# A change to a kernel

A Trainium2 kernel in Tile. Each change is traced through the code before it is run; then its result is given, and at the end why.

## The inputs

From the reference program:

~~~python
D_MODEL = 1024
BATCH = 1
SEQ = 1024
DEPTH = 1
FOURIER_GROUPS = 4
FOURIER_GROUP_DIM = 128
D_FOURIER = FOURIER_GROUPS * FOURIER_GROUP_DIM
D_CONV = D_MODEL
CONV_WIDTH = 3
N_BRANCHES = 2
D_IN_PROJ = D_FOURIER + 3 * D_CONV + N_BRANCHES * D_MODEL
N_EXPERTS = 16
EC_CAPACITY = 2
D_EXPERT = 2048
N_MOD = 6
RMS_EPS = 1e-6
kernel_name = "hybrid_fourier_shortconv_ecmoe_block"
_drawn_inputs = setup_inputs
def setup_inputs(seed: int = 0) -> dict:
    key = jax.random.key(seed)
    ks = jax.random.split(key, 20)
    f32 = jnp.float32
    nrm = lambda k, shape, scale: (jax.random.normal(k, shape, f32) * scale).astype(f32)
    D = D_MODEL
    return {
        "x": nrm(ks[0], (BATCH, SEQ, D), 1.0),
        "c": nrm(ks[1], (BATCH, D), 1.0),
        "w_ada": nrm(ks[2], (DEPTH, D, N_MOD * D), 0.5 * D ** -0.5),
        "b_ada": nrm(ks[3], (DEPTH, N_MOD * D), 0.02),
        "g_norm_mix": 1.0 + nrm(ks[4], (DEPTH, D), 0.02),
        "w_in": nrm(ks[5], (DEPTH, D, D_IN_PROJ), D ** -0.5),
        "b_gate": nrm(ks[6], (DEPTH, N_BRANCHES * D), 0.02),
        "w_fourier": nrm(ks[7], (DEPTH, D_FOURIER, D), D_FOURIER ** -0.5),
        "w_conv": nrm(ks[8], (DEPTH, CONV_WIDTH, D_CONV), CONV_WIDTH ** -0.5),
        "w_conv_out": nrm(ks[9], (DEPTH, D_CONV, D), D_CONV ** -0.5),
        "w_o": nrm(ks[10], (DEPTH, D, D), D ** -0.5),
        "g_norm_moe": 1.0 + nrm(ks[11], (DEPTH, D), 0.02),
        "w_router": nrm(ks[12], (DEPTH, D, N_EXPERTS), D ** -0.5),
        "b_router": nrm(ks[13], (DEPTH, N_EXPERTS), 0.01),
        "w_gate_e": nrm(ks[14], (DEPTH, N_EXPERTS, D, D_EXPERT), D ** -0.5),
        "w_up_e": nrm(ks[15], (DEPTH, N_EXPERTS, D, D_EXPERT), D ** -0.5),
        "w_down_e": nrm(ks[16], (DEPTH, N_EXPERTS, D_EXPERT, D), D_EXPERT ** -0.5),
        "g_final": 1.0 + nrm(ks[17], (D,), 0.02),
    }
def setup_inputs(seed=0):
    import zlib
    import numpy as np
    out = dict(_drawn_inputs(seed))
    spreads = {}
    factors = {'b_ada': 2.846,
     'g_norm_mix': 7.05,
     'b_gate': 8.0,
     'g_norm_moe': 53.294,
     'b_router': 64.0,
     'g_final': 8.56,
     'w_fourier': 3.914}
    for name, (base, spread) in spreads.items():
        noise = np.random.default_rng([zlib.crc32(name.encode()), seed]).standard_normal(out[name].shape)
        drawn = base * np.exp(spread * noise) if base else spread * noise
        out[name] = __import__('jax').numpy.asarray(drawn.astype(out[name].dtype))
    for name, factor in factors.items():
        out[name] = (out[name] * factor).astype(out[name].dtype)
    return out
~~~

## The kernel

This version passes the check below. Parts that the changes do not touch are left out, as marked.

~~~python
import numpy as np
import concourse.bass as bass
import concourse.tile as tile
from concourse import mybir
F32 = mybir.dt.float32
F32R = mybir.dt.float32r
BF16 = mybir.dt.bfloat16
I32 = mybir.dt.int32
AF = mybir.ActivationFunctionType
OP = mybir.AluOpType
AX = mybir.AxisListType
PSUM = bass.MemoryType.PSUM
P = 128
D = 1024
S = 1024
KD = D // P
ST = S // P
NE = 16
DE = 2048
EPS = 1e-6
CAP = 2 * S // NE
STEPS0 = [(32 * i, 32) for i in range(6)]
STEPS1 = [(192 + 4 * i, 4) for i in range(15)]
NJS = 192 + 60
NRA, NRB, NRC, NWO = 9, 5, 3, 6
NWS = 3
NSH = 7
FIN = ((7, 0), (7, 2), (6, 4), (2, 6))
def host_tables():
    f = {}
    p = np.arange(P)
    f["ident"] = np.eye(P)
    f["ones"] = np.ones((P, P))
    f["tri"] = (p[:, None] < p[None, :]).astype(np.float64)
    f["slot"] = np.broadcast_to(p[None, :] - 999.0, (P, P))
    f["tok"] = np.stack([np.broadcast_to(np.arange(ST)[None, :], (P, ST)),
                         np.broadcast_to(p[:, None], (P, ST))], 2).reshape(P, 2 * ST)
    f["neghalf"] = np.full((P, 2), -0.5)
    f["nmask"] = np.where(p % 64, 1.0, 0.0)[:, None]
    f["alts"] = np.stack([(-1.0) ** p, np.zeros(P)], 1)
    f["one2"] = np.broadcast_to(np.array([[1.0, 0.0]]), (P, 2))
    f["altk"] = np.broadcast_to(((-1.0) ** np.arange(512))[None, :], (P, 512))
    c = np.arange(P)[:, None]
    nrm = 1.0 / np.sqrt(1024.0 * 128.0)
    m = np.arange(66)[None, :]
    ang = 2 * np.pi * ((c * m) % 128) / 128
    f["dfte"] = np.where(m <= 64, np.cos(ang), 0.0) * nrm
    f["dfto"] = (np.sin(ang) * nrm)[:, 0:64]
    seg, col, parts = {}, 0, []
    for k, v in f.items():
        seg[k] = (col, col + v.shape[1])
        col += v.shape[1]
        parts.append(np.asarray(v, np.float32))
    s = np.arange(512)[:, None]
    k = np.arange(512)[None, :]
    ang = 2 * np.pi * ((s * k) % 1024) / 1024
    idx = np.zeros((P, 4), np.int64)
    r = np.arange(64)
    for pr in range(2):
        for h in range(2):
            g = 2 * pr + h
            idx[64 * h + r, 2 * pr] = g * 128 + r
            idx[64 * h + r, 2 * pr + 1] = g * 128 + (128 - r) % 128
    js = [np.arange(1 << b) << (30 - b * (i + 1)) for b, n in ((5, 6), (2, 15)) for i in range(n)]
    idx = np.concatenate([idx, np.broadcast_to(np.concatenate(js)[None, :], (P, NJS))], 1)
    return (seg, np.ascontiguousarray(np.concatenate(parts, 1)),
            np.cos(ang).astype(np.float32), np.sin(ang).astype(np.float32),
            np.ascontiguousarray(idx.astype(np.int32)))
SEG, TF, TCOS, TSIN, TIDX = host_tables()
class Block:
    def __init__(self, tc, io, out, dbg=None):
        self.tc = tc
        self.nc = tc.nc
        self.io = io
        self.out = out
        self.dbg = dbg or {}
    def split(self, hi, lo, src):
        self.nc.scalar.activation(hi, src, AF.Copy)
        self.nc.vector.tensor_tensor(lo, src, hi, op=OP.subtract)
    def seg(self, name):
        a, b = SEG[name]
        return self.io["tf"][:, a:b]
    def mm3(self, outs, lhs, rhs, first=True, last=True):
        nc = self.nc
        lh, ll = lhs
        for n, o in enumerate(outs):
            rh, rl = rhs[n]
            nc.tensor.matmul(o, lhsT=lh, rhs=rh, start=first, stop=False)
        for n, o in enumerate(outs):
            rh, rl = rhs[n]
            nc.tensor.matmul(o, lhsT=lh, rhs=rl, start=False, stop=False)
        for n, o in enumerate(outs):
            rh, rl = rhs[n]
            nc.tensor.matmul(o, lhsT=ll, rhs=rh, start=False, stop=last)
    def ramp(self, pool, tmp):
        nc = self.nc
        io = self.io
        b = self.B
        hf = pool.tile([P, KD, 512], F32, name="hf")
        hg = pool.tile([P, 4, 512], F32, name="hg")
        A = self.cpool.tile([P, KD], F32, name="scale")
        B = self.cpool.tile([P, KD], F32, name="shift")
        def load_x(t):
            x = tmp.tile([P, D], F32, name="x", bufs=4)
            nc.sync.dma_start(out=x, in_=io["x"][0, t * P:(t + 1) * P, :])
            return x
        def norm(x):
            sq = tmp.tile([P, D], BF16, name="sq")
            ss = pool.tile([P, 1], F32, name="ss", bufs=4)
            nc.scalar.activation(sq, x, AF.Square, accum_out=ss)
            rs = self.rstd(pool, ss, "x")
            d = pool.tile([P, P], F32, name="diag", bufs=4)
            nc.vector.tensor_scalar(d, self.ident, rs, None, op0=OP.mult)
            return x, d
        def turn(xs, k):
            ps = self.pss.tile([P, 512], F32, name="sm")
            for i, (x, d) in enumerate(xs):
                nc.tensor.matmul(ps[:, i * P:(i + 1) * P], lhsT=x[:, k * P:(k + 1) * P], rhs=d, start=True, stop=True)
            return ps
        def load_ada(h):
            ws = []
            for k in range(KD):
                w = self.ld.tile([P, 2, 512], F32, name="ld")
                nc.sync.dma_start(out=w, in_=io["w_ada"][0, k * P:(k + 1) * P, 0:2048]
                                  .rearrange("p (a h n) -> p h a n", a=2, h=2)[:, h])
                yield w
        def ada(h):
            acc = tmp.tile([P, 2, 512], F32, name="acc", bufs=2)
            for k, w in enumerate(load_ada(h)):
                if k == 0:
                    nc.vector.tensor_scalar(acc, w, self.cact[:, 0:1], None, op0=OP.mult)
                else:
                    nc.vector.scalar_tensor_tensor(acc, in0=w, scalar=self.cact[:, k:k + 1], in1=acc,
                                                   op0=OP.mult, op1=OP.add)
            return acc
        def modulation(h, acc):
            ps = self.pss.tile([P, 512], F32, name="sm")
            for a in range(2):
                for j in range(4):
                    nc.tensor.matmul(ps[:, 4 * a + j:4 * a + j + 1], lhsT=acc[:, a, j * P:(j + 1) * P],
                                     rhs=self.ones[:, 0:1], start=True, stop=True)
            hs = slice(4 * h, 4 * h + 4)
            nc.vector.tensor_tensor(B[:, hs], ps[:, 0:4], self.bada[:, hs], op=OP.add)
            nc.vector.tensor_tensor(A[:, hs], ps[:, 4:8], self.bada[:, 8 + 4 * h:12 + 4 * h], op=OP.add)
            nc.vector.scalar_tensor_tensor(A[:, hs], in0=A[:, hs], scalar=1.0, in1=self.gmix[:, hs],
                                           op0=OP.add, op1=OP.mult)
        def shape(h, k, q):
            if k % 2:
                nc.scalar.activation(h, h, AF.Identity, scale=A[:, k:k + 1], bias=B[:, k:k + 1])
                nc.scalar.activation(q[0][:, k % 4, :], h, AF.Copy)
            else:
                nc.scalar.activation(q[0][:, k % 4, :], h, AF.Identity, scale=A[:, k:k + 1], bias=B[:, k:k + 1])
                nc.vector.tensor_scalar(h, h, A[:, k:k + 1], B[:, k:k + 1], op0=OP.mult, op1=OP.add)
            nc.vector.tensor_tensor(q[1][:, k % 4, :], h, q[0][:, k % 4, :], op=OP.subtract)
        def halfprod(ps, w, q, first):
            for k in range(4):
                for i, (x, y) in enumerate(((w[0], q[0]), (w[0], q[1]), (w[1], q[0]))):
                    nc.tensor.matmul(ps, lhsT=x[:, k, :], rhs=y[:, k, :], start=first and k == 0 and i == 0,
                                     stop=not first and k == 3 and i == 2)
        def split_w(i, h, a):
            hi = self.wsp.tile([P, 4, P], F32R, name="wh")
            lo = self.wsp.tile([P, 4, P], F32R, name="wl")
            self.split(hi, lo, self.wpair[i][h][:, :, a * P:a * P + P])
            return hi, lo
# ... lines 165 to 179 left out
        pn = [[self.pab.tile([P, 512], F32, name=n) for n in ("pa", "pb", "pc")] for _ in range(2)]
# ... lines 181 to 196 left out
        for k in range(4):
            t1 = self.wsum.tile([P, 512], F32, name="s")
# ... lines 199 to 203 left out
        for k in range(4, 8):
            h22 = pool.tile([P, 512], F32, name="h22")
# ... lines 206 to 216 left out
        pn = [self.pab.tile([P, 512], F32, name=n) for n in ("pa", "pb")]
# ... lines 218 to 222 left out
    def sums(self, hf, hg):
        nc = self.nc
        b = self.B
        for k in range(4):
            t3 = hg[:, k, :]
            self.split(b["t3"][0][:, k, :], b["t3"][1][:, k, :], t3)
            nc.vector.tensor_tensor(hf[:, k, :], t3, hf[:, k, :], op=OP.add)
            self.split(b["t2"][0][:, k, :], b["t2"][1][:, k, :], hf[:, k, :])
            nc.vector.tensor_tensor(hf[:, k + 4, :], hf[:, k + 4, :], hf[:, k, :], op=OP.subtract)
            self.split(b["t4"][0][:, k, :], b["t4"][1][:, k, :], hf[:, k + 4, :])
    def load_pair(self, i, halves=(0, 1)):
        if i >= len(self.pairs):
            return
        nc = self.nc
        c0 = self.pairs[i]
        r = self.wpair.setdefault(i, {})
        for h in halves:
            if h not in r:
                r[h] = self.ld.tile([P, 4, 256], F32, name="ld")
                nc.sync.dma_start(out=r[h], in_=self.io["w_in"][0, 512 * h:512 * h + 512, c0:c0 + 256]
                                  .rearrange("(k p) n -> p k n", p=P))
    def split_pair(self, i):
        nc = self.nc
        self.load_pair(i)
        r = self.wpair.pop(i)
        r0, r1 = r[0], r[1]
        a11, a21, a12, a22 = r0[:, :, 0:P], r0[:, :, P:256], r1[:, :, 0:P], r1[:, :, P:256]
        def sp(x):
            hi = self.wsp.tile([P, 4, P], F32R, name="wh")
            lo = self.wsp.tile([P, 4, P], F32R, name="wl")
            self.split(hi, lo, x)
            return hi, lo
        def tt(x, y, op):
            o = self.wsum.tile([P, 4, P], F32, name="s")
            nc.vector.tensor_tensor(o, x, y, op=op)
            return o
# ... lines 259 to 266 left out
        yield sp(a22)
    def prod(self, o, a, b, first, last):
        nc = self.nc
        for k in range(4):
            for i, (x, y) in enumerate(((a[0], b[0]), (a[0], b[1]), (a[1], b[0]))):
                nc.tensor.matmul(o, lhsT=x[:, k, :], rhs=y[:, k, :], start=first and k == 0 and i == 0,
                                 stop=last and k == 3 and i == 2, skip_group_check=True)
    def project(self, i, c12, c21, c22):
        nc = self.nc
        w = self.split_pair(i)
        B = self.B
        pa = self.pab.tile([P, 512], F32, name="pa")
        pb = self.pab.tile([P, 512], F32, name="pb")
        pc = self.pab.tile([P, 512], F32, name="pc")
        p1 = self.p15.tile([P, 512], F32, name="p1")
        p5 = self.p15.tile([P, 512], F32, name="p5")
# ... lines 283 to 299 left out
    def fold_u(self, g, p0, p1):
        nc = self.nc
        u1 = self.p15.tile([P, 512], F32, name=("p1", "p5")[g % 2])
        nc.scalar.activation(u1, p1, AF.Copy)
        eo = self.ld.tile([P, D], F32, name="ld")
        nc.vector.tensor_copy(eo[:, 0:1], p0[:, 0:1])
        nc.vector.memset(eo[:, 512:513], 0.0)
        nc.vector.tensor_tensor(eo[:, 1:512], p0[:, 1:512], u1[:, 511:0:-1], op=OP.add)
        nc.vector.tensor_tensor(eo[:, 513:1024], p0[:, 1:512], u1[:, 511:0:-1], op=OP.subtract)
        nc.vector.tensor_copy(self.u512[:, g:g + 1], u1[:, 0:1])
        nc.gpsimd.dma_start(out=self.eo_d[g * P:(g + 1) * P, :], in_=eo)
    def ada_rest(self, pool, q):
        nc = self.nc
        io = self.io
        acc = pool.tile([P, D], F32, name="acc")
# ... lines 315 to 317 left out
        for k in range(KD):
            w = self.ld.tile([P, D], F32, name="ld")
# ... lines 320 to 323 left out
        row = pool.tile([1, D], F32, name="acc")
        for i in range(2):
            ps = self.pss.tile([P, 512], F32, name="sm")
            nc.tensor.matmul(ps[0:1, :], lhsT=self.ones[:, 0:1], rhs=acc[:, i * 512:i * 512 + 512],
                             start=True, stop=True)
            nc.scalar.activation(row[:, i * 512:(i + 1) * 512], ps[0:1, :], AF.Copy)
        nc.gpsimd.dma_start(out=self.mod_d[0:1, q * D:(q + 1) * D], in_=row)
    def conv(self, pool, n, i):
        nc = self.nc
        def pair(i, t, o=0):
            return self.project(i, t[:, 0, 512 + o:1024 + o], t[:, 1, o:512 + o], t[:, 1, 512 + o:1024 + o])
        v = pool.tile([P, 2, S], F32, name="q", bufs=2)
        pa = pair(i, v)
        nc.scalar.activation(v[:, 0, 0:512], pa, AF.Copy)
        cv = pool.tile([P, 2, S + 2], F32, name="cv")
# ... lines 339 to 344 left out
        t = pool.tile([P, 2, S], F32, name="q", bufs=2)
# ... lines 346 to 352 left out
        b = pool.tile([P, 2, S], F32, name="q", bufs=2)
# ... lines 354 to 356 left out
        nc.vector.tensor_tensor(t[:, 1, :], b[:, 1, :], t[:, 1, :], op=OP.mult)
        nc.gpsimd.dma_start(out=self.cv_d[256 * n:256 * n + 256, :].rearrange("(h p) s -> p h s", p=P), in_=t)
    def gate(self, pool, n, i):
        nc = self.nc
        t = pool.tile([P, 2, S], F32, name="q", bufs=2)
        pa = self.project(i, t[:, 0, 512:1024], t[:, 1, 0:512], t[:, 1, 512:1024])
        nc.scalar.activation(t[:, 0, 0:512], pa, AF.Sigmoid, bias=self.bgate[:, 2 * n:2 * n + 1])
        nc.scalar.activation(t[:, 0, 512:1024], t[:, 0, 512:1024], AF.Sigmoid, bias=self.bgate[:, 2 * n:2 * n + 1])
        nc.scalar.activation(t[:, 1, :], t[:, 1, :], AF.Sigmoid, bias=self.bgate[:, 2 * n + 1:2 * n + 2])
        nc.gpsimd.dma_start(out=self.sg_d[256 * n:256 * n + 256, :].rearrange("(h p) s -> p h s", p=P), in_=t)
    def fourier(self, pool, tmp):
        nc = self.nc
        io = self.io
        a, b = SEG["alts"][0], SEG["altk"][1]
        rf = tmp.tile([P, b - a], F32, name="rf")
        nc.gpsimd.dma_start(out=rf, in_=io["tf"][:, a:b])
        rr = tmp.tile([P, b - a], F32R, name="rr")
        nc.vector.tensor_copy(rr, rf)
        r = {n: rr[:, SEG[n][0] - a:SEG[n][1] - a] for n in ("alts", "one2", "altk")}
        idx = tmp.tile([P, 4], I32, name="fidx")
        nc.gpsimd.dma_start(out=idx, in_=io["ti"][:, 0:4])
        nmask = tmp.tile([P, 1], F32, name="nmask")
        nc.gpsimd.dma_start(out=nmask, in_=self.seg("nmask"))
        eos = []
        raws = {}
        def load_table(n):
            raws[n] = []
            for i in range(2):
                raw = self.ld.tile([P, 2, 512], F32, name="ld")
                nc.sync.dma_start(out=raw, in_=io[n][256 * i:256 * i + 256, :].rearrange("(k p) n -> p k n", p=P))
                raws[n].append(raw)
        for g in range(4):
            eo = self.ld.tile([P, D], F32, name="ld")
            nc.sync.dma_start(out=eo, in_=self.eo_d[g * P:(g + 1) * P, :])
            eos.append(eo)
        load_table("cos")
        vl = tmp.tile([P, 4, 96], F32, name="vl")
        rl = tmp.tile([1, 96], F32, name="rl")
# ... lines 395 to 397 left out
        def table(n):
            hi = pool.tile([P, 4, 512], F32R, name=n + "hi")
            lo = pool.tile([P, 4, 512], F32R, name=n + "lo")
            for i in range(2):
                self.split(hi[:, 2 * i:2 * i + 2, :], lo[:, 2 * i:2 * i + 2, :], raws[n][i])
            tab[n] = (hi, lo)
        pparts, qparts = [], []
        vs = {}
        def channel(g):
            pr, h = g // 2, g % 2
            if h == 0:
                vs[pr] = ([tmp.tile([P, 4, P], F32R, name="ve" + x, bufs=2) for x in "hl"],
                          [tmp.tile([P, 4, P], F32R, name="vo" + x, bufs=2) for x in "hl"],
                          [tmp.tile([1, P], F32R, name="row" + x, bufs=2) for x in "hl"])
# ... lines 412 to 414 left out
            eo = self.psm.tile([P, 2, 4, P], F32, name="mm")
# ... lines 416 to 421 left out
            rw = self.pss.tile([P, 512], F32, name="sm")
# ... lines 423 to 429 left out
        def posq(pr):
            vo = vs[pr][1]
            q = self.psm.tile([P, S], F32, name="mm")[:, 0:512]
            for st in range(4):
                self.mm3([q], (vo[0][:, st, :], vo[1][:, st, :]), [(tab["sin"][0][:, st, :], tab["sin"][1][:, st, :])],
                         first=(st == 0), last=(st == 3))
            qh = pool.tile([P, 512], F32R, name=f"q{pr}h")
            ql = pool.tile([P, 512], F32R, name=f"q{pr}l")
            self.split(qh, ql, q)
            qparts.append((qh, ql))
# ... lines 440 to 452 left out
        vlr = [tmp.tile([P, 4, 96], F32R, name="vl" + x) for x in "hl"]
        rlr = [tmp.tile([1, 96], F32R, name="rl" + x) for x in "hl"]
# ... lines 455 to 461 left out
        wp = [pool.tile([P, 2, D], F32R, name="cos" + x) for x in ("hi", "lo")]
        wm = [pool.tile([P, 2, D], F32R, name="sin" + x) for x in ("hi", "lo")]
        for pr in range(2):
            fb = []
            for i in range(2):
                x = self.ld.tile([P, D], F32, name="ld")
# ... lines 468 to 471 left out
            w = self.ld.tile([P, D], F32, name="ld")
# ... lines 473 to 476 left out
        wl = self.ld.tile([P, D], F32, name="ld")[0:96, :]
# ... lines 478 to 481 left out
        wls = pool.tile([96, D], F32R, name="wls")
# ... lines 483 to 485 left out
    def load_cv(self, k):
        t = self.ld.tile([P, S], F32, name="ld")
        self.nc.sync.dma_start(out=t, in_=self.cv_d[k * P:(k + 1) * P, :])
        self.split(self.chi[:, k, :], self.clo[:, k, :], t)
    def load_wc(self, j):
        if j >= KD or j in self.wc:
            return
        nc = self.nc
        raw = self.ld.tile([P, KD, P], F32, name="ld")
        nc.sync.dma_start(out=raw, in_=self.io["w_conv_out"][0, :, j * P:(j + 1) * P].rearrange("(k p) n -> p k n", p=P))
        hi = self.wsp.tile([P, KD, P], F32R, name="whi")
        lo = self.wsp.tile([P, KD, P], F32R, name="wlo")
        self.split(hi, lo, raw)
        self.wc[j] = (hi, lo)
    def merge(self, j):
# ... lines 501 to 505 left out
        ps = self.psm.tile([P, S], F32, name="mm")
# ... lines 507 to 511 left out
        sb = self.ld.tile([P, S], F32, name="ld")
        nc.sync.dma_start(out=sb, in_=self.sg_d[D + j * P:D + (j + 1) * P, :])
        sa = self.ld.tile([P, S], F32, name="ld")
        nc.sync.dma_start(out=sa, in_=self.sg_d[js, :])
        nc.vector.tensor_tensor(sb, ps, sb, op=OP.mult)
        pq = self.psm.tile([P, 1024], F32, name="mm")
        ny = self.pss.tile([P, 512], F32, name="sm")
# ... lines 519 to 532 left out
    def merge_out(self, pool, j, js, pq, ny, sa, sb):
        nc = self.nc
        qs = pool.tile([P, 512], F32, name="qs")
        nc.scalar.activation(qs, pq[:, 512:1024], AF.Copy)
        ya = pool.tile([P, S], F32, name="ya")
        nc.vector.tensor_tensor(ya[:, 0:512], pq[:, 0:512], qs, op=OP.subtract)
        nc.vector.tensor_copy(ya[:, 512:513], ny[:, 0:1])
        nc.vector.tensor_tensor(ya[:, 1023:512:-1], pq[:, 1:512], qs[:, 1:512], op=OP.add)
        nc.vector.tensor_tensor(ya, ya, sa, op=OP.mult)
        nc.vector.tensor_tensor(ya, ya, sb, op=OP.add)
        nc.gpsimd.dma_start(out=self.z_d[js, :], in_=ya)
        return ya
    def load_wo(self, pool, k):
        raw = pool.tile([P, D], F32, name="ld")
        self.nc.sync.dma_start(out=raw, in_=self.io["w_o"][0, k * P:(k + 1) * P, :])
        self.nc.gpsimd.tensor_tensor(raw, raw, self.gm, op=OP.mult)
        return raw
    def consts(self, pool, tmp):
        nc = self.nc
        self.ident = pool.tile([P, P], F32, name="ident")
        nc.scalar.dma_start(out=self.ident, in_=self.seg("ident"))
        self.vrow = tmp.tile([72, P], F32, name="vrow")
        io = self.io
        r = 0
        for name, n in (("c", 8), ("b_ada", 16), ("b_gate", 16), ("w_conv", 24), ("g_norm_mix", 8)):
# ... lines 558 to 560 left out
            if name == "w_conv":
                src = src[0].rearrange("w (a b) -> (w a) b", b=P)
            else:
                src = src.rearrange("o (a b) -> (o a) b", b=P)
            nc.scalar.dma_start(out=self.vrow[r:r + n, :], in_=src)
            r += n
        ps = self.pss.tile([P, 512], F32, name="sm")
        nc.tensor.transpose(ps[:, 0:72], self.vrow, self.ident[0:72, 0:72])
        self.col = pool.tile([P, 72], F32, name="col")
        nc.vector.tensor_copy(self.col, ps[:, 0:72])
        self.cact = pool.tile([P, 8], F32, name="cact")
# ... lines 572 to 574 left out
        for n in ("ones", "neghalf", "dfte", "dfto"):
            a, b = SEG[n]
            t = pool.tile([P, b - a], F32, name=n)
            nc.scalar.dma_start(out=t, in_=self.seg(n))
            setattr(self, n, t)
    def rstd(self, pool, ss, name):
        nc = self.nc
        n = ss.shape[1]
        ms = pool.tile([P, n], F32, name=name + "ms")
        nc.vector.tensor_scalar(ms, ss, 1.0 / D, EPS, op0=OP.mult, op1=OP.add)
        rs = pool.tile([P, n], F32, name=name + "rs", bufs=2)
        nc.gpsimd.tensor_tensor(rs, ms, self.neghalf[:, 0:n], op=OP.pow)
        return rs
    def posdft(self, pool, v, row, cos, r, m, nm):
        nc = self.nc
        mm = self.psm.tile([P, S], F32, name="mm")
        ps, p5 = mm[:, 0:512], mm[:, 512:1024]
        vh, vl = v
        for st in range(4):
            self.mm3([ps[0:m, :]], (vh[:, st, :], vl[:, st, :]), [(cos[0][:, st, :], cos[1][:, st, :])],
                     first=(st == 0), last=False)
        for i, x in enumerate(row):
            nc.tensor.matmul(ps[0:m, :], lhsT=x, rhs=r["altk"][0:1, :], start=False, stop=(i == 1))
# ... lines 598 to 604 left out
        if nm == "l":
            st = pool.tile([96, 514], F32R, name="lst")
# ... lines 607 to 611 left out
        hi = pool.tile([P, 514], F32R, name=nm + "h")
        lo = pool.tile([P, 514], F32R, name=nm + "l")
# ... lines 614 to 616 left out
    def mix_start(self, pool, wpool, woraw, ya, last):
        nc = self.nc
        io = self.io
        def load_z(t, k1=KD):
            ts = slice(t * P, (t + 1) * P)
            zr = self.ld.tile([P, KD, P], F32, name="ld")
            nc.sync.dma_start(out=zr[:, 0:k1, :], in_=self.z_d[0:k1 * P, ts].rearrange("(k p) s -> p k s", p=P))
            return zr
        def split_z(zr, k1=KD):
            z = [pool.tile([P, KD, P], F32R, name="z" + x, bufs=2) for x in "hl"]
            self.split(z[0][:, 0:k1, :], z[1][:, 0:k1, :], zr[:, 0:k1, :])
            return z
        def split_wo(k):
            self.split(self.wo[0][:, k, :], self.wo[1][:, k, :], woraw[k])
        self.wo = [wpool.tile([P, KD, D], F32R, name="wo" + x) for x in "hl"]
        def fill(k, ya):
            for t in range(2):
                self.split(zs[t][0][:, k, :], zs[t][1][:, k, :], ya[:, t * P:t * P + P])
# ... lines 635 to 637 left out
        for k in range(4):
            split_wo(k)
        ya = last()
        fill(KD - 1, ya)
        for k in range(4, KD):
            split_wo(k)
        self.mixo = (split_z, load_z, zs)
    def mix_out(self, pool):
        nc = self.nc
        io = self.io
        split_z, load_z, zs = self.mixo
        def turn(x2):
            xth = pool.tile([P, KD, P], F32R, name="hth")
            xtl = pool.tile([P, KD, P], F32R, name="htl")
            pt = self.psm.tile([P, KD, P], F32, name="mm")
            for hf in range(2):
                hs = slice(4 * hf, 4 * hf + 4)
                for k in range(4 * hf, 4 * hf + 4):
                    nc.tensor.transpose(pt[:, k, :], x2[:, k * P:(k + 1) * P], self.ident)
                self.split(xth[:, hs, :], xtl[:, hs, :], pt[:, hs, :])
            return xth, xtl
        def logits(t, rs, xth, xtl):
            pl = self.pss.tile([P, 512], F32, name="sm")
            for k in range(KD):
                nc.tensor.matmul(pl[:, 0:2 * NE], lhsT=xth[:, k, :], rhs=wr[:, k, :], start=(k == 0), stop=False,
                                 skip_group_check=True)
                nc.tensor.matmul(pl[:, 0:NE], lhsT=xtl[:, k, :], rhs=wr[:, k, 0:NE], start=False, stop=(k == KD - 1),
                                 skip_group_check=True)
            lg = pool.tile([P, NE], F32, name="lg", bufs=2)
            nc.vector.scalar_tensor_tensor(lg, in0=pl[:, 0:NE], scalar=rs, in1=rb, op0=OP.mult, op1=OP.add)
            nc.vector.scalar_tensor_tensor(lg, in0=pl[:, NE:2 * NE], scalar=rs, in1=lg, op0=OP.mult, op1=OP.add)
            mx = pool.tile([P, 1], F32, name="mx", bufs=2)
            nc.vector.tensor_reduce(mx, lg, axis=AX.X, op=OP.max)
            nc.vector.tensor_scalar(lg, lg, mx, None, op0=OP.subtract)
            se = pool.tile([P, 1], F32, name="se", bufs=2)
# ... lines 673 to 676 left out
        for t in range(ST):
            ts = slice(t * P, (t + 1) * P)
            zh, zl = zs.pop(0)
            x2 = self.ld.tile([P, D], F32, name="ld")
            nc.sync.dma_start(out=x2, in_=io["x"][0, ts, :])
            if t == 0:
                sf = pool.tile([P, D], F32, name="sf")
                nc.sync.dma_start(out=sf, in_=self.mod_d[0:1, 1024:2048].partition_broadcast(P))
                a2 = pool.tile([P, D], F32, name="a2")
                nc.sync.dma_start(out=a2, in_=self.mod_d[0:1, 2048:3072].partition_broadcast(P))
                gn = pool.tile([P, D], F32, name="h2")
                nc.sync.dma_start(out=gn, in_=io["g_norm_moe"].partition_broadcast(P))
                nc.vector.scalar_tensor_tensor(a2, in0=a2, scalar=1.0, in1=gn, op0=OP.add, op1=OP.mult)
            if t == 1:
                vr = pool.tile([24, P], F32, name="vr")
                nc.sync.dma_start(out=vr[0:16, :], in_=self.mod_d[:, 1024:3072].rearrange("o (a b) -> (o a) b", b=P))
                nc.sync.dma_start(out=vr[16:24, :], in_=io["g_norm_moe"].rearrange("o (a b) -> (o a) b", b=P))
                wrf = pool.tile([P, KD, NE], F32, name="wrf")
                nc.sync.dma_start(out=wrf, in_=io["w_router"][0].rearrange("(k p) e -> p k e", p=P))
                rb = pool.tile([P, NE], F32, name="rb")
                nc.sync.dma_start(out=rb, in_=io["b_router"].partition_broadcast(P))
                pv = self.pss.tile([P, 512], F32, name="sm")
                nc.tensor.transpose(pv[:, 0:24], vr, self.ident[0:24, 0:24])
                vc = pool.tile([P, 24], F32, name="vc")
# ... lines 701 to 703 left out
                wsf = pool.tile([P, KD, NE], F32, name="wsf")
                nc.vector.tensor_tensor(wsf, wrf, vc[:, 0:8, None].to_broadcast([P, KD, NE]), op=OP.mult)
                nc.vector.tensor_tensor(wrf, wrf, vc[:, 16:24, None].to_broadcast([P, KD, NE]), op=OP.mult)
                wr = pool.tile([P, KD, 2 * NE], F32R, name="wr")
                self.split(wr[:, :, 0:NE], wr[:, :, NE:], wrf)
                pv = self.pss.tile([P, 512], F32, name="sm")
                for k in range(KD):
                    nc.tensor.matmul(pv[:, 0:NE], lhsT=self.ones, rhs=wsf[:, k, :], start=(k == 0), stop=(k == KD - 1))
                nc.vector.tensor_tensor(rb, rb, pv[:, 0:NE], op=OP.add)
            if 0 < t < ST - 1:
                zs.append(split_z(load_z(t + 1)))
            ps = self.psm.tile([P, D], F32, name="mm")
            for k in range(KD):
                if k == 6 and prev is not None:
                    logits(t - 1, prev[1], *turn(prev[0]))
                self.mm3([ps[:, 0:512], ps[:, 512:1024]], (zh[:, k, :], zl[:, k, :]),
                         [(self.wo[0][:, k, n:n + 512], self.wo[1][:, k, n:n + 512]) for n in (0, 512)],
                         first=(k == 0), last=(k == KD - 1))
            h2 = pool.tile([P, D], F32, name="h2")
            ss = pool.tile([P, 2], F32, name="ss2", bufs=2)
# ... lines 724 to 728 left out
            for i in range(2):
                cs = slice(512 * i, 512 * i + 512)
                nc.scalar.activation(h2[:, cs], x2[:, cs], AF.Square, accum_out=ss[:, i:i + 1])
            eng = nc.sync if t == ST - 1 else nc.gpsimd
            self.afterld = eng.dma_start(out=self.x2_d[ts, :], in_=x2).ins
            nc.vector.tensor_tensor(ss[:, 0:1], ss[:, 0:1], ss[:, 1:2], op=OP.add)
            rs = self.rstd(pool, ss[:, 0:1], "y")
            if t == ST - 1:
                logits(t, rs, *xt)
            for i in range(2):
# ... lines 739 to 741 left out
                nc.vector.tensor_tensor(h2[:, cs], h2[:, cs], sf[:, cs], op=OP.add)
            nc.gpsimd.dma_start(out=self.h2_d[ts, :], in_=h2)
            prev = (x2, rs)
    def router_consts(self, pool):
        nc = self.nc
        self.js = pool.tile([P, NJS], I32, name="js")
        nc.sync.dma_start(out=self.js, in_=self.io["ti"][:, 4:4 + NJS])
        self.pos = pool.tile([P, ST, NE], F32, name="pos")
        self.v5 = pool.tile([P, ST, NE, 5], BF16, name="v5")
        tk = self.tok.rearrange("p (t a) -> p t a", a=2)
        nc.vector.tensor_copy(self.v5[:, :, :, 0:2], tk[:, :, None, :].to_broadcast([P, ST, NE, 2]))
    def weights3(self, pool, e0, e1):
        nc = self.nc
        res = self.prob[:, :, e0:e1]
        for i in range(3):
            dst = self.v5[:, :, e0:e1, 2 + i]
            nc.vector.tensor_copy(dst, res)
            if i < 2:
                nres = pool.tile([P, ST, e1 - e0], F32, name=f"res{i}_{e0}")
                nc.vector.tensor_tensor(nres, res, dst, op=OP.subtract)
                res = nres
    def router(self, pool, e0, e1, steps):
# ... lines 764 to 767 left out
        base = pool.tile([P, ne, 1], F32, name="base" + tg)
        nc.vector.memset(base, 0.0)
        for col, J in steps:
            cand = pool.tile([P, ne, J], I32, name="cand" + tg)
# ... lines 772 to 774 left out
            mask = pool.tile([P, ST, ne, J], BF16, name="mask" + tg)
# ... lines 776 to 778 left out
            ps = self.ptp.tile([P, 512], F32, name="tp")
# ... lines 780 to 783 left out
            ok = pool.tile([P, ne, J], F32, name="ok" + tg)
            nc.vector.scalar_tensor_tensor(ok, in0=ps[:, 0:J * ne].rearrange("p (e j) -> p e j", j=J),
                                           scalar=CAP - 0.5, in1=cf, op0=OP.is_ge, op1=OP.mult)
            base = pool.tile([P, ne, 1], F32, name="base2" + tg)
            nc.vector.tensor_reduce(base, ok, axis=AX.X, op=OP.max)
        ge = pool.tile([P, ST, 2, ne], BF16, name="ge" + tg)
        tb = base.rearrange("p e o -> p o e")
# ... lines 791 to 794 left out
        for d in (1, 2, 4):
            nx = pool.tile([P, ST, 2 * ne], BF16, name=f"ec{d}" + tg)
# ... lines 797 to 800 left out
        ps = self.ptp.tile([P, 512], F32, name="tp")
# ... lines 802 to 805 left out
        pn = self.ptp.tile([P, 512], F32, name="tp")
# ... lines 807 to 809 left out
        ng = pool.tile([P, 1, ne], F32, name="ng" + tg)
        nc.vector.tensor_scalar(ng[:, 0, :], pn[:, 0:ne], -999.0, None, op0=OP.add)
        pos = self.pos[:, :, e0:e1]
        po2 = pool.tile([P, ST, ne], F32, name="po2" + tg)
# ... lines 814 to 817 left out
        self.after = nc.vector.tensor_tensor(pos, pos, po2, op=OP.add).ins
        self.ranked = e1
    def route_rest(self, pool):
        yield from self.router(pool, 1, 2, STEPS0)
        self.weights3(pool, 1, NE)
        yield from self.router(pool, 2, NE, STEPS1)
    def pick(self, pool, e):
        nc = self.nc
        oh = pool.tile([P, ST, P], BF16, name="oh")
        nc.vector.tensor_tensor(oh, self.pos[:, :, e:e + 1].to_broadcast([P, ST, P]),
                                self.slot[:, None, :].to_broadcast([P, ST, P]), op=OP.is_equal)
        ps = self.ptp.tile([P, 512], F32, name="tp")
        for t in range(ST):
            nc.tensor.matmul(ps[:, 0:5], lhsT=oh[:, t, :], rhs=self.v5[:, t, e, :], start=(t == 0), stop=(t == ST - 1))
        idx = pool.tile([P, 1], I32, name="idx", bufs=3)
        r5 = pool.tile([P, 5], F32, name="r5", bufs=2)
        nc.vector.tensor_copy(r5, ps[:, 0:5])
        nc.vector.scalar_tensor_tensor(idx, in0=r5[:, 0:1], scalar=float(P), in1=r5[:, 1:2], op0=OP.mult, op1=OP.add)
        val = pool.tile([P, 1], F32, name="val", bufs=3)
        self.after = nc.vector.tensor_reduce(val, r5[:, 2:5], axis=AX.X, op=OP.add).ins
        xg = pool.tile([P, D], F32, name="xg")
        self.gather = nc.gpsimd.indirect_dma_start(
            out=xg, out_offset=None, in_=self.h2_d, in_offset=bass.IndirectOffsetOnAxis(ap=idx[:, 0:1], axis=0)).ins
        return idx, val, xg
    def turn(self, pool, idx, val, xg):
        nc = self.nc
        xh = pool.tile([P, KD, P], F32R, name="xh")
        xl = pool.tile([P, KD, P], F32R, name="xl")
        for hf in range(2):
            pt = self.ptp.tile([P, 4, P], F32, name="tp")
            for k in range(4):
                nc.tensor.transpose(pt[:, k, :], xg[:, (4 * hf + k) * P:(4 * hf + k + 1) * P], self.ident)
            self.split(xh[:, 4 * hf:4 * hf + 4, :], xl[:, 4 * hf:4 * hf + 4, :], pt)
        return idx, val, xh, xl
    def fetch(self, eng=None):
        eng = eng or self.nc.sync
# ... lines 854 to 858 left out
        raw = p.tile([P, 2048], F32, name="raw")
        assert name or self.scattered
        k = (r1 - r0) // P
        src = self.io[name][0, e] if name else self.x2_d
        eng.dma_start(out=raw.rearrange("p (k n) -> p k n", k=k),
                      in_=src[r0:r1, c0:c1].rearrange("(k p) n -> p k n", p=P))
        self.units.append((None if name else r0 // P, raw))
        self.nfetch += 1
    def unit(self, rows):
        row, raw = self.units.pop(0)
        while row is not None:
            self.rows.append((row, raw))
            row, raw = self.units.pop(0)
        nc = self.nc
        for i in range(2):
            hi = self.wsp.tile([P, 1024], F32R, name="whi")
            lo = self.wsp.tile([P, 1024], F32R, name="wlo")
            src = raw[:, 1024 * i:1024 * i + 1024]
            if self.npop < NWS:
                nc.scalar.activation(hi, src, AF.Copy)
                nc.gpsimd.tensor_tensor(lo, src, hi, op=OP.subtract)
            else:
                self.split(hi, lo, src)
            self.npop += 1
            if i:
                if self.npop <= NWS:
                    with self.tc.issue_after(self.gather):
                        self.fetch(nc.gpsimd)
                else:
                    self.fetch()
            yield hi.rearrange("p (k n) -> p k n", k=rows // 2), lo.rearrange("p (k n) -> p k n", k=rows // 2)
    def expert(self, pool, e, picked, side):
        nc = self.nc
        idx, val, xh, xl = picked
        last = e == NE - 1
        hs = {}
        ht = {}
        self.rows = []
        y = self.py.tile([P, D], F32, name="y")
        def up(fc, name):
            ps = self.pau.tile([P, 512], F32, name=name)
            k = 0
            for b in range(2):
                for j, (wh, wl) in enumerate(self.unit(4)):
                    if j == 0 or self.ranked < 2:
                        next(side, None)
                    for i in range(2):
                        self.mm3x(ps, (xh[:, k, :], xl[:, k, :]), (wh[:, i, :], wl[:, i, :]), k == 0, k == KD - 1)
                        k += 1
            return ps
        def put(fc):
            pt = self.ptp.tile([P, 4, P], F32, name="tp")
            h = hs.pop(fc)
            for i in range(4):
                nc.tensor.transpose(pt[:, i, :], h[:, i * P:(i + 1) * P], self.ident)
            hh = pool.tile([P, 4, P], F32R, name="hth", bufs=2)
            hl = pool.tile([P, 4, P], F32R, name="htl", bufs=2)
            self.split(hh, hl, pt)
            ht[fc] = (hh, hl)
        def down(fc, b):
            for i, (wh, wl) in enumerate(self.unit(2)):
                if i == 0:
                    next(side, None)
                f = 4 * fc + 2 * b + i
                self.mm3([y[:, 0:512], y[:, 512:1024]], [t[:, 2 * b + i, :] for t in ht[fc]],
                         [(wh[:, 0, n:n + 512], wl[:, 0, n:n + 512]) for n in (0, 512)],
                         first=(f == 0), last=(f == 15))
        if last:
            self.gl = pool.tile([P, D], F32, name="ys")
            nc.gpsimd.dma_start(out=self.gl, in_=self.io["g_final"].rearrange("(o d) -> o d", o=1)
                                .partition_broadcast(P))
        for fc in range(4):
            pa = up(fc, "a")
            if fc:
                put(fc - 1)
            pu = up(fc, "u")
            h = pool.tile([P, 512], F32, name="h", bufs=2)
            nc.scalar.activation(h, pa, AF.Silu)
            nc.vector.tensor_tensor(h, pu, h, op=OP.mult)
            hs[fc] = h
            if fc == 1:
                if last:
                    xg = pool.tile([P, D], F32, name="xg")
                    nc.gpsimd.indirect_dma_start(out=xg, out_offset=None, in_=self.x2_d,
                                                 in_offset=bass.IndirectOffsetOnAxis(ap=idx[:, 0:1], axis=0))
                else:
                    while self.ranked < e + 2:
                        next(side, None)
                    with self.tc.issue_after(self.after):
                        nxt = self.pick(pool, e + 1)
            if fc:
                down(fc - 1, 0)
                if fc == 3:
                    put(3)
                down(fc - 1, 1)
        down(3, 0)
        if not last:
            nxt = self.turn(pool, *nxt)
        if not last:
            down(3, 1)
            ys = pool.tile([P, D], F32, name="ys")
            nc.vector.scalar_tensor_tensor(ys, in0=y, scalar=val, in1=self.gf, op0=OP.mult, op1=OP.mult)
            nc.gpsimd.indirect_dma_start(out=self.x2_d, out_offset=bass.IndirectOffsetOnAxis(ap=idx[:, 0:1], axis=0),
                                         in_=ys, in_offset=None, compute_op=OP.add)
            self.scattered = e == NE - 2
            return nxt
        w = list(self.unit(2))
        ends = []
        for r in self.rows:
            ends.append(self.final(pool, *r))
            if len(ends) > 1:
                ends.pop(0)()
        ends.pop(0)()
        ss = pool.tile([P, 2], F32, name="sse")
        for n in range(2):
            cs = slice(512 * n, 512 * n + 512)
            for i, (wh, wl) in enumerate(w):
                self.mm3x(y[:, cs], [t[:, 2 + i, :] for t in ht[3]], (wh[:, 0, cs], wl[:, 0, cs]), False, i == 1)
            h = pool.tile([P, 512], F32, name="h", bufs=2)
            nc.vector.scalar_tensor_tensor(h, in0=y[:, cs], scalar=val, in1=self.gf[:, cs], op0=OP.mult, op1=OP.mult)
            nc.vector.tensor_tensor(xg[:, cs], xg[:, cs], h, op=OP.add)
            nc.scalar.activation(h, xg[:, cs], AF.Square, accum_out=ss[:, n:n + 1])
        nc.vector.tensor_tensor(ss[:, 0:1], ss[:, 0:1], ss[:, 1:2], op=OP.add)
        rs = self.rstd(pool, ss[:, 0:1], "e")
        nc.vector.scalar_tensor_tensor(xg, in0=xg, scalar=rs, in1=self.gl, op0=OP.mult, op1=OP.mult)
        nc.gpsimd.indirect_dma_start(out=self.out[0], out_offset=bass.IndirectOffsetOnAxis(ap=idx[:, 0:1], axis=0),
                                     in_=xg, in_offset=None)
    def mm3x(self, o, lhs, rhs, first, last):
        nc = self.nc
        nc.tensor.matmul(o, lhsT=lhs[0], rhs=rhs[0], start=first, stop=False)
        nc.tensor.matmul(o, lhsT=lhs[1], rhs=rhs[0], start=False, stop=False)
        nc.tensor.matmul(o, lhsT=lhs[0], rhs=rhs[1], start=False, stop=last)
    def final(self, pool, t, x):
        nc = self.nc
        x = x.rearrange("p (a d) -> p a d", a=2)
        ss = pool.tile([P, 2], F32, name="ss3", bufs=2)
        for a in range(2):
            sq = pool.tile([P, D], BF16, name="oh")
            nc.scalar.activation(sq, x[:, a, :], AF.Square, accum_out=ss[:, a:a + 1])
        rs = self.rstd(pool, ss, "f")
        nc.vector.scalar_tensor_tensor(x[:, 0, :], in0=x[:, 0, :], scalar=rs[:, 0:1], in1=self.gl,
                                       op0=OP.mult, op1=OP.mult)
        nc.scalar.activation(x[:, 1, :], x[:, 1, :], AF.Copy, scale=rs[:, 1:2])
        def end():
            nc.gpsimd.tensor_tensor(x[:, 1, :], x[:, 1, :], self.gl, op=OP.mult)
            nc.sync.dma_start(out=self.out[0, t * P:(t + 2) * P, :].rearrange("(a p) d -> p a d", p=P), in_=x)
        return end
    def run(self):
# ... lines 1007 to 1011 left out
        self.mod_d = tc.dram_tile([1, 4096], F32, name="mod_d")
        self.x2_d = tc.dram_tile([S, D], F32, name="x2_d")
        self.h2_d = tc.dram_tile([S, D], F32, name="h2_d")
        def pool(name, side="left", bufs=1, **kw):
            g = tc.tile_pool(name=name, bufs=bufs, side=side, reuse_waits="tile", **kw)
            return g, g.__enter__()
        def close(*gs):
            for g in gs:
                g.__exit__(None, None, None)
        gconst, self.cpool = pool("const")
        self.prob = self.cpool.tile([P, ST, NE], F32, name="prob")
        self.u512 = self.cpool.tile([P, 4], F32, name="u512")
        gpab, self.pab = pool("pab", bufs=2, space=PSUM)
        gpss, self.pss = pool("pss", bufs=2, space=PSUM)
        gld, self.ld = pool("ld", "right", bufs=6)
        gset, bset = pool("bset", "right")
        self.B = {n: [bset.tile([P, 4, 512], F32R, name=n + x) for x in "hl"]
                  for n in ("11", "21", "22", "t1", "t4")}
        gwsp, self.wsp = pool("wsp", bufs=6)
        gwsum, self.wsum = pool("wsum", bufs=3)
        gp15, self.p15 = pool("p15")
# ... lines 1033 to 1037 left out
        gr, r = pool("ramp")
        gr2, r2 = pool("ramp2", "right")
        self.consts(self.cpool, r2)
        hf, hg = self.ramp(r, r2)
        close(gr2)
        gset2, bset2 = pool("bset2", "right")
        for n in ("t2", "t3"):
            self.B[n] = [bset2.tile([P, 4, 512], F32R, name=n + x) for x in "hl"]
# ... lines 1046 to 1050 left out
        for n in range(8):
# ... lines 1052 to 1055 left out
            for _ in range(n % 2):
                for _ in ar:
                    pass
        close(ga, gp15, gwsum, gwsp, gset2, gset, gpss, gpab)
        gpsm, self.psm = pool("psm", bufs=3, space=PSUM)
        gpss, self.pss = pool("pss2", bufs=2, space=PSUM)
        gcv, cv = pool("cvp", "right")
        self.chi = cv.tile([P, KD, S], F32R, name="chi")
        self.clo = cv.tile([P, KD, S], F32R, name="clo")
        gfb, fb = pool("fourb", "right")
        gwsp, self.wsp = pool("wsp2", "right", bufs=2)
        gfa, fa = pool("foura")
        self.wc = {}
        self.fourier(fb, fa)
        close(gfa)
        gm, m = pool("merge")
        gor, wor = pool("worw", bufs=NWO)
        woraw = []
        for j in range(KD):
            mg = self.merge(j)
            if j == 5:
                self.gm = m.tile([P, D], F32, name="gm")
                nc.sync.dma_start(out=self.gm, in_=self.mod_d[0:1, 0:1024].partition_broadcast(P))
                woraw = [self.load_wo(wor, k) for k in range(NWO)]
            if j < KD - 1:
                ya = self.merge_out(m, j, *mg)
        close(gwsp, gfb, gcv)
        gwo, wo = pool("wo", "right")
        gmo, mo = pool("mixo", "right")
        self.ulist = []
        for e in range(NE):
            dn = [("w_down_e", e, 256 * b, 256 * b + 256, 0, D) for b in range(8)]
            for f in range(4):
# ... lines 1089 to 1093 left out
        for i, t in FIN:
            self.ulist.insert(len(self.ulist) - i, (None, NE - 1, P * t, P * t + 256, 0, D))
        self.nfetch, self.npop, self.units = 0, 0, []
        def last():
            return self.merge_out(m, KD - 1, *mg)
        self.mix_start(mo, wo, woraw, ya, last)
        close(gor, gm)
        gc, p = pool("moec")
        self.onesb = p.tile([P, P], BF16, name="onesb")
        nc.vector.memset(self.onesb, 1.0)
        self.trib = p.tile([P, P], BF16, name="trib")
        nc.gpsimd.dma_start(out=self.trib, in_=self.seg("tri"))
        for n in ("slot", "tok"):
            a, b = SEG[n]
            t = p.tile([P, b - a], F32, name=n)
            nc.sync.dma_start(out=t, in_=self.seg(n))
            setattr(self, n, t)
        self.router_consts(p)
        graw, raw = pool("rawa", bufs=NRA)
        self.mix_out(mo)
        self.ring = [raw] * NRA
        for _ in range(NRA):
            self.fetch()
        close(gmo, gwo, gld, gpss, gpsm)
        gptp, self.ptp = pool("ptp", bufs=2, space=PSUM)
        gpau, self.pau = pool("pau", bufs=2, space=PSUM)
        gpy, self.py = pool("py", space=PSUM)
        gwsp, self.wsp = pool("mwsp", "right", bufs=NWS)
        grawb, rawb = pool("rawb", "right", bufs=NRB)
        grawc, rawc = pool("rawc", "right", bufs=NRC)
        self.ring = [raw] * NRA + [rawb] * NRB + [rawc] * NRC
        with tc.issue_after(self.afterld):
            for _ in range(NRB):
                self.fetch()
        gmp, mp = pool("moe")
        self.gf = mp.tile([P, D], F32, name="gf")
        nc.sync.dma_start(out=self.gf, in_=self.mod_d[0:1, 3072:4096].partition_broadcast(P))
        for _ in self.router(mp, 0, 1, STEPS0):
            pass
        with tc.issue_after(self.after):
            self.weights3(mp, 0, 1)
            picked = self.pick(mp, 0)
        with tc.issue_after(self.gather):
            for _ in range(NRC):
                self.fetch(nc.gpsimd)
        with tc.issue_after(self.after):
            side = self.route_rest(mp)
            for _ in range(NSH):
                next(side)
        picked = self.turn(mp, *picked)
        for e in range(NE):
            picked = self.expert(mp, e, picked, side)
        close(grawc, grawb, gwsp, gmp, graw, gc, gpy, gpau, gptp, gconst)
_INS = ["x", "c", "w_ada", "b_ada", "g_norm_mix", "w_in", "b_gate", "w_fourier", "w_conv", "w_conv_out", "w_o",
        "g_norm_moe", "w_router", "b_router", "w_gate_e", "w_up_e", "w_down_e", "g_final"]
_TABLES = {"tf": TF, "cos": TCOS, "sin": TSIN, "ti": TIDX}
def kernel(**inputs):
    import concourse.bacc as bacc
    from concourse.bass_utils import run_bass_kernel_spmd
    nc = bacc.Bacc("TRN2", target_bir_lowering=False, num_devices=1)
    arrays, io = {}, {}
    for name in _INS + list(_TABLES):
        a = np.ascontiguousarray(inputs[name] if name in inputs else _TABLES[name])
        arrays[f"in_{name}_dram"] = a
        io[name] = nc.dram_tensor(f"in_{name}_dram", a.shape, mybir.dt.from_np(a.dtype), kind="ExternalInput").ap()
    out = nc.dram_tensor("out_0_dram", (1, S, D), F32, kind="ExternalOutput").ap()
# ... lines 1160 to 1164 left out
~~~

## The check

Each version is built for the chip and then run in the instruction-level simulator with its race detector on. The run must end, and the outputs must be finite and agree with the reference within bounds. A version can fail by a data race, a semaphore race, a deadlock, NaN or inf, wrong values, a read of memory that it has not written, or a refusal by the build. The simulator fills memory that was never written with NaN and refuses most reads of bytes that still belong to an earlier tile. Tile gives a tile its slot at its first write; tiles of one tag take their slots in the order in which the code first writes them, while other ready work may be reordered; a deadlock over slots is found when the kernel is built.

## Change 1, to the kernel above

~~~diff
--- before.py
+++ after.py
@@ -22,8 +22,8 @@
 STEPS0 = [(32 * i, 32) for i in range(6)]
 STEPS1 = [(192 + 4 * i, 4) for i in range(15)]
 NJS = 192 + 60
-NRA, NRB, NRC, NWO = 9, 5, 3, 6
-NWS = 3
+NRA, NRB, NRC, NWO = 8, 4, 2, 6
+NWS, NWB = 3, 6
 NSH = 7
 FIN = ((7, 0), (7, 2), (6, 4), (2, 6))
 def host_tables():
@@ -905,6 +905,8 @@
                     for i in range(2):
                         self.mm3x(ps, (xh[:, k, :], xl[:, k, :]), (wh[:, i, :], wl[:, i, :]), k == 0, k == KD - 1)
                         k += 1
+                if self.left:
+                    self.left.pop()()
             return ps
         def put(fc):
             pt = self.ptp.tile([P, 4, P], F32, name="tp")
@@ -923,12 +925,12 @@
                 self.mm3([y[:, 0:512], y[:, 512:1024]], [t[:, 2 * b + i, :] for t in ht[fc]],
                          [(wh[:, 0, n:n + 512], wl[:, 0, n:n + 512]) for n in (0, 512)],
                          first=(f == 0), last=(f == 15))
-        if last:
-            self.gl = pool.tile([P, D], F32, name="ys")
-            nc.gpsimd.dma_start(out=self.gl, in_=self.io["g_final"].rearrange("(o d) -> o d", o=1)
-                                .partition_broadcast(P))
         for fc in range(4):
             pa = up(fc, "a")
+            if last and fc == 0:
+                self.gl = pool.tile([P, D], F32, name="ys")
+                nc.gpsimd.dma_start(out=self.gl, in_=self.io["g_final"].rearrange("(o d) -> o d", o=1)
+                                    .partition_broadcast(P))
             if fc:
                 put(fc - 1)
             pu = up(fc, "u")
@@ -956,11 +958,14 @@
             nxt = self.turn(pool, *nxt)
         if not last:
             down(3, 1)
-            ys = pool.tile([P, D], F32, name="ys")
-            nc.vector.scalar_tensor_tensor(ys, in0=y, scalar=val, in1=self.gf, op0=OP.mult, op1=OP.mult)
-            nc.gpsimd.indirect_dma_start(out=self.x2_d, out_offset=bass.IndirectOffsetOnAxis(ap=idx[:, 0:1], axis=0),
-                                         in_=ys, in_offset=None, compute_op=OP.add)
-            self.scattered = e == NE - 2
+            def add():
+                ys = pool.tile([P, D], F32, name="ys")
+                nc.vector.scalar_tensor_tensor(ys, in0=y, scalar=val, in1=self.gf, op0=OP.mult, op1=OP.mult)
+                nc.gpsimd.indirect_dma_start(out=self.x2_d,
+                                             out_offset=bass.IndirectOffsetOnAxis(ap=idx[:, 0:1], axis=0),
+                                             in_=ys, in_offset=None, compute_op=OP.add)
+                self.scattered = e == NE - 2
+            self.left.append(add)
             return nxt
         w = list(self.unit(2))
         ends = []
@@ -1118,7 +1123,7 @@
         gptp, self.ptp = pool("ptp", bufs=2, space=PSUM)
         gpau, self.pau = pool("pau", bufs=2, space=PSUM)
         gpy, self.py = pool("py", space=PSUM)
-        gwsp, self.wsp = pool("mwsp", "right", bufs=NWS)
+        gwsp, self.wsp = pool("mwsp", "right", bufs=NWB)
         grawb, rawb = pool("rawb", "right", bufs=NRB)
         grawc, rawc = pool("rawc", "right", bufs=NRC)
         self.ring = [raw] * NRA + [rawb] * NRB + [rawc] * NRC
@@ -1141,6 +1146,7 @@
             for _ in range(NSH):
                 next(side)
         picked = self.turn(mp, *picked)
+        self.left = []
         for e in range(NE):
             picked = self.expert(mp, e, picked, side)
         close(grawc, grawb, gwsp, gmp, graw, gc, gpy, gpau, gptp, gconst)
~~~

### Trace

1. The diff, hunk by hunk.
 - Constants: `NRA, NRB, NRC` go 9, 5, 3 to 8, 4, 2 (tag "raw" in pools rawa, rawb, rawc). `NWS` stays 3 and `NWB = 6` is new.
 - `up`: after each `b`, `self.left.pop()()` runs if the list holds something.
 - `expert`: the load of `self.gl` (tag "ys") moves from before the `fc` loop to after `up(0, "a")`.
 - `expert` tail: the `ys` multiply, the accumulating scatter into `x2_d` and `self.scattered` go into a closure `add`, appended to `self.left`.
 - `run`: pool mwsp gets `bufs=NWB`, and `self.left = []` is set before the expert loop.

2. Space. One "raw" tile is 2048 × 4 = 8192 bytes per partition. One `whi` or `wlo` tile is 1024 × 4 = 4096 bytes.
 - Before: 17 × 8192 + 2 × 3 × 4096 = 139264 + 24576 = 163840.
 - After: 14 × 8192 + 2 × 6 × 4096 = 114688 + 49152 = 163840.
 - The left stack loses 8192 bytes (rawa). The right stack gains 24576 − 8192 − 8192 = 8192.
 - The expert-phase sum is unchanged. During `mix_out` only rawa is open of these, and it is smaller. No space is lost.

3. Placement. The right stack used to put mwsp (24 KiB) over the bytes of ld (6 × 4 KiB), and rawb and rawc (64 KiB) over wo (2 × 8 × 1024 × 4 = 64 KiB). Now mwsp reaches 24 KiB into wo, and rawc ends 8 KiB into mixo. Could an early fetch overwrite or wait in a circle?
 - The pools carry `reuse_waits="tile"`, so a first write waits for the old tiles' accessors.
 - The rawc fetches are issued on gpsimd under `issue_after(self.gather)`. That gather reads `h2_d`, whose stores come from mixo's `h2` tiles.
 - Every mixo instruction precedes these fetches in the code and needs nothing from them, so the waits point backwards only.

4. Ring arithmetic. The head of `fetch` is left out (lines 854 to 858). The printed callers fill 8, then 4, then 2, and `self.ring = [raw] * NRA + [rawb] * NRB + [rawc] * NRC` has the same order and length 14. Each weight unit calls `self.fetch()` at `i == 1`, after both halves of its raw tile have been read by the splits. Unit 0 frees a raw slot and calls for index 14; unit 13 frees a rawc slot and calls for 27. The demand keeps one period.

5. `NWS` in `unit`. `if self.npop < NWS` selects the gpsimd subtraction for halves 0, 1, 2, and `self.npop <= NWS` holds at `i == 1` only for unit 0, with npop 2. The constant remains 3, so both are as before. Only the depth of `whi` and `wlo` grows, and more slots cannot create a slot wait.

6. The assertion `assert name or self.scattered`. Is `scattered` now set too late?
 - The list has 16 × 24 = 384 weight units: 16 up and 8 down per expert, by the calls in `expert`.
 - The `FIN` insertions land at 384 − 7 = 377, 385 − 7 = 378, 386 − 6 = 380 and 387 − 2 = 385. The final length is 388.
 - When unit u reaches `i == 1`, it fetches index 14 + u. Index 377 is thus fetched at u = 363.
 - Expert 15 starts at unit 360. `up(0, "a")` consumes 360 and 361, and the closure of expert 14 runs after `b = 0`, hence after unit 360. `up(0, "u")` consumes 362 and 363.
 - So `self.scattered = e == NE - 2` becomes True, with e = 14 in the closure, before the fetch at 363. With the old ring of 17, index 377 would have been fetched inside unit 360, ahead of the closure; the smaller ring removes that.

7. Slots held by the `FIN` rows. Four row tiles stay live until `final`. The next users of their ring places would be 391, 392, 394 and 399, all beyond 387. No weight fetch waits for a row tile. Fetch calls total 14 + 384 = 398, at least 388, so every unit arrives. The calls past the end rely on the unprinted head of `fetch`; before the change there were 401, so the overrun is smaller.

8. The deferred read of `y`. Pool py has one buffer of 4 KiB, two PSUM banks. Expert e+1 calls `y = self.py.tile(...)` at its start, while y of e is still to be read. Does that take the slot away?
 - A slot is given at the first write. For e+1 that is the first `mm3` of `down(0, 0)`, reached at `fc == 1`.
 - The closure's multiply, `in0=y`, comes during `up(0, "a")`, before it in the code. The matmul with `first=(f == 0)` waits for that Vector read.
 - Nothing the read needs lies behind the matmul: it needs `down(3, 1)` of expert e, `val` and `self.gf`.

9. Operands kept longer. `idx` and `val` have `bufs=3`. At the closure of e, the live ones are those of e and e+1; e+2 is picked at `fc == 1` of expert e+1, afterwards. Names `y`, `val`, `idx`, `pool` and `e` are locals of the finished call and are not rebound there, so the right tiles are captured. For expert 0, `self.left` is an empty list. In the middle, expert 8 pops the closure of 7 and appends its own. Expert 15 pops that of 14 and appends none, so none is left undone.

10. Tag "ys", one slot. `gl` shares it with `ys`. Had the load remained at the top of expert 15, gl would be first written before ys of expert 14 while living to the end. The code now tests `last and fc == 0` after `up(0, "a")`, so the order is ys of 14, its scatter, then gl. The gpsimd load waits for the scatter to finish, and the scatter waits only for earlier work. All readers of `self.gl` are in `final` and at the tail, after the load.

11. DRAM order on `x2_d`. The Trainium skill's DMA page warns that an accumulating DMA reads its destination and writes later, so another access must wait on its semaphore. The scatters remain in expert order on the same `x2_d` tile, which Tile tracks. The scatter of 14 precedes in the code both the row fetches (units 363 and later) and expert 15's gather at `fc == 1`. The sync queue may stall on index 377 until scatter 14 lands. That scatter needs only matmuls through unit 359, fed by fetches already issued, so no circle forms.

12. Engine legality. The moved instructions are unchanged: a Vector multiply with a single PSUM tensor operand (`y`; `val` and `gf` are in SBUF), and an accumulating DMA issued from gpsimd, which the skill's DMA page requires for accumulation. PSUM pools are untouched: ptp 2, pau 4, py 2, eight banks.

13. Weighing. No step found a fault. The riskiest new access is the multiply of `y` after the next expert has asked for its own y; first write order, with `down(0, 0)` after the closure, closes it. Next is the row fetch, closed by unit 363 following unit 360. The remaining uncertainty is the unprinted head of `fetch`, on which no fault is shown. The forecast is that this version will pass.

Verdict before the run: it passes the check (chance of passing: 90 in 100).

### Result

The version passed the check. It also gave the right result on a Trainium2 chip.

## Why change 1 passed

A near version deadlocked:

~~~text
DeadlockException: Deadlock detected!
Tile ys_15984 (needed by I-15985, InstTensorScalarPtr from kernel.py::963) is waiting for a slot of tag 'ys' (without tag= or offset=, a tile's tag is its name) of pool 'moe' (bufs=1); all of that tag's slots are held by ys_15959.
Tile y_15958 (needed by I-16169, InstMatmult from kernel.py::88) is waiting for a slot of tag 'y' (without tag= or offset=, a tile's tag is its name) of pool 'py' (bufs=1); all of that tag's slots are held by y_15331.
[cut]
~~~

From that version to this one:

~~~diff
--- before.py
+++ after.py
@@ -926,10 +926,10 @@
                          [(wh[:, 0, n:n + 512], wl[:, 0, n:n + 512]) for n in (0, 512)],
                          first=(f == 0), last=(f == 15))
-        for _ in range(1 if last else 0):
-            self.gl = pool.tile([P, D], F32, name="ys")
-            nc.gpsimd.dma_start(out=self.gl, in_=self.io["g_final"].rearrange("(o d) -> o d", o=1)
-                                .partition_broadcast(P))
         for fc in range(4):
             pa = up(fc, "a")
+            if last and fc == 0:
+                self.gl = pool.tile([P, D], F32, name="ys")
+                nc.gpsimd.dma_start(out=self.gl, in_=self.io["g_final"].rearrange("(o d) -> o d", o=1)
+                                    .partition_broadcast(P))
             if fc:
                 put(fc - 1)
~~~

The riskiest place is tag `ys` in pool `moe`, which has one slot. The change delays the `ys` of expert 14 into the closure `add`, which `self.left.pop()()` runs inside expert 15's `up(0, "a")`. `self.gl` uses the same tag, and it lives until the readers in `final` and the last `scalar_tensor_tensor` of `xg`.

The first half of the rule is stated under "The check", and the message shows the second: tiles of one tag are first written in code order, and a slot returns only after its holder's last access. Here `if last and fc == 0:` stands after `pa = up(fc, "a")`, so `ys` of 14 is written and scattered first, and only then is `gl` loaded.

The near version created `gl` before the loop. Its message shows `ys_15984`, needed by I-15985, an `InstTensorScalarPtr` that fits the closure's multiply, waiting for a slot held by `ys_15959`, which by code order is `gl`. That multiply is the last reader of `y_15331`, so the next `y_15958` could not be written by I-16169. Expert 15 could not accumulate, `gl` was never finished with, and the circle closed.

Before the change, the old order was protected because expert 14 wrote and scattered its `ys` in its own tail, ahead of `gl`.

The trace in hindsight. Step 10 decided it: it put `gl` after the `ys` of expert 14 and named the danger of a load left at the top, which the near run confirms. Step 8 gave the other half, the single `y` slot. Its list of what the multiply of `y` needs was incomplete: the multiply also needs the one slot of `ys`, which is what it waited for in the near version. Step 10 made good that omission, so step 8's conclusion holds for this version. The ring sums recount correctly: 163840 bytes on both sides, row indices 377, 378, 380 and 385, and index 377 fetched at unit 363, after the closure that follows unit 360. Step 7 leaned on the unprinted head of `fetch` for calls beyond index 387; the pass settles that doubt for the build and the simulator. The chip run gave the right result too.

To carry over. When a tile's write is deferred into a later call, check every other tile of its tag that the later call writes earlier in the code, above all one that lives to the kernel's end in a one-slot pool.
